# A change to a kernel

A Trainium2 kernel in raw Bass. Each change is traced through the code before it is run; then its result is given, and at the end why.

## The inputs

From the reference program:

~~~python
D_MODEL = 1024
BATCH = 1
SEQ = 256
DEPTH = 2
GRID_W = 64
N_BRANCH = 4
BRANCH_W = 256
HEAD_DIM = 64
ATT_HEADS = 4
ATT_KV_HEADS = 2
ATT_BLOCK = 128
ROPE_THETA = 10000.0
QK_EPS = 1e-6
RW_HEADS = 4
RW_DECAY_LORA = 64
RW_A_LORA = 64
RW_G_LORA = 128
RW_GN_EPS = 64e-5
RW_SIZES = (BRANCH_W, BRANCH_W, BRANCH_W, RW_DECAY_LORA, RW_DECAY_LORA, RW_A_LORA, RW_G_LORA)
RW_COLS = sum(RW_SIZES)
S5_GROUP = 16
S5_GROUPS = BRANCH_W // S5_GROUP
S5_STATE = 64
ML_HEADS = 4
ML_CHUNK = 64
ML_CONV_W = 5
IN_SIZES = (ATT_HEADS * HEAD_DIM, ATT_KV_HEADS * HEAD_DIM, ATT_KV_HEADS * HEAD_DIM, RW_COLS, BRANCH_W,
            2 * BRANCH_W, BRANCH_W, 2 * ML_HEADS, 2 * ML_HEADS, BRANCH_W)
IN_COLS = sum(IN_SIZES)
D_FF = 2816
N_EXPERTS = 8
TOP_K = 2
D_FF_EXPERT = 3584
N_DENSE = (DEPTH + 1) // 2
N_MOE = DEPTH // 2
ALPHA = (2 * DEPTH) ** 0.25
BETA = (8 * DEPTH) ** -0.25
LN_EPS = 1e-5
kernel_name = 'hybrid_gated_parallel_encoder'
~~~

The reference program's inputs, by name, type and shape:

~~~text
x: float32 [1, 256, 1024]
w_in: float32 [2, 1024, 2896]
b_in: float32 [2, 2896]
att_gq: float32 [2, 64]
att_gk: float32 [2, 64]
rw_mix: float32 [2, 2, 1088]
rw_w0: float32 [2, 2, 256]
rw_w2: float32 [2, 2, 64, 256]
rw_a0: float32 [2, 256]
rw_a2: float32 [2, 64, 256]
rw_g2: float32 [2, 128, 256]
rw_kk: float32 [2, 256]
rw_ka: float32 [2, 256]
rw_rk: float32 [2, 4, 64]
rw_ln_g: float32 [2, 256]
rw_ln_b: float32 [2, 256]
s5_lam_re: float32 [2, 2, 16, 64]
s5_lam_im: float32 [2, 2, 16, 64]
s5_log_dt: float32 [2, 2, 16]
s5_b_re: float32 [2, 16, 64, 16]
s5_b_im: float32 [2, 16, 64, 16]
s5_c_re: float32 [2, 2, 16, 16, 64]
s5_c_im: float32 [2, 2, 16, 16, 64]
s5_d: float32 [2, 256]
s5_glu_w: float32 [2, 256, 256]
s5_glu_b: float32 [2, 256]
ml_conv_w: float32 [2, 5, 512]
ml_conv_b: float32 [2, 512]
ml_ib: float32 [2, 2, 4]
ml_fb: float32 [2, 2, 4]
w_gate: float32 [2, 4, 1024, 1024]
b_gate: float32 [2, 4, 1024]
w_branch: float32 [2, 4, 256, 1024]
w_out: float32 [2, 1024, 1024]
ln1_g: float32 [2, 1024]
ln1_b: float32 [2, 1024]
ffn_w1: float32 [1, 1024, 2816]
ffn_w3: float32 [1, 1024, 2816]
ffn_w2: float32 [1, 2816, 1024]
moe_router: float32 [1, 1024, 8]
moe_w1: float32 [1, 8, 1024, 3584]
moe_w3: float32 [1, 8, 1024, 3584]
moe_w2: float32 [1, 8, 3584, 1024]
ln2_g: float32 [2, 1024]
ln2_b: float32 [2, 1024]
~~~

## The kernel

This version passes the check below. Parts that the changes do not touch are left out, as marked.

~~~python
from contextlib import ExitStack
import numpy as np
import concourse.bass as bass
from concourse import mybir
from concourse.alu_op_type import AluOpType as ALU
F32 = mybir.dt.float32
I32 = mybir.dt.int32
U32 = mybir.dt.uint32
ACT = mybir.ActivationFunctionType
AX = mybir.AxisListType.X
P = 128
T = 256
# ... lines 13 to 18 left out
HD = 64
CH = 64
NCH = T // CH
# ... lines 22 to 26 left out
CAP = 88
# ... lines 28 to 57 left out
for _name, _n in [("ident", P), ("mean64", P), ("sum64", P), ("rot", P), ("cos", T), ("sin", T), ("cmask", 4 * CH),
                  ("lmask", 12 * CH), ("reset", T), ("trow", T), ("win", 2 * 3 * P), ("before", P), ("ones", P),
                  ("cap", CAP), ("eye64", CH), ("e8", NE), ("eps", 8), ("resid", 2 * P)]:
    CO[_name] = (sum(n for _, n in CO.values()), _n)
NCO = sum(n for _, n in CO.values())
def constants():
# ... lines 64 to 68 left out
    put("ident", np.eye(P))
# ... lines 70 to 86 left out
    j, i = (p % CH)[:, None], np.arange(CH)[None, :]
    put("cmask", np.concatenate([j < i, j <= i, j > i, j >= i], 1))
    lm = []
    for d in range(2):
        for lev in range(6):
            s = 1 << lev
# ... lines 93 to 96 left out
    put("reset", np.broadcast_to((t % CH != 0), (P, T)))
# ... lines 98 to 114 left out
def encoder(nc, A):
    with ExitStack() as ctx:
# ... lines 117 to 120 left out
        banks = [ctx.enter_context(nc.psum_tensor(f"bank{i}", [P, 512], F32)) for i in range(8)]
# ... lines 122 to 156 left out
        ident = C("ident")
        EPS6, EPSG, EPSL, HALFPI = (C("eps", k, 1) for k in range(4))
        S = {n: sem(n) for n in (
# ... lines 160 to 163 left out
            "rw_sq", "rw_ss", "rw_bonus", "rw_V", "rw_cum", "rw_exp", "rw_feat", "rw_tok", "rw_M", "rw_CT", "rw_P",
# ... lines 165 to 182 left out
        def stepper(eng, own):
            def step(ins, name=None, hold=True):
                name = name or own
                inc(ins, name)
                if hold:
                    eng.wait_ge(S[name], issued[name])
# ... lines 189 to 193 left out
        def add_unit(key, src, shape):
# ... lines 195 to 197 left out
            dst = slot(u)[:, 0:n].rearrange(f"p ({' '.join(names)}) -> p {' '.join(names)}",
                                            **dict(zip(names, shape)))
            units[key] = u
            stream.append((key, src, dst))
        first_ff = {}
        for L in range(DEPTH):
            for k, (j, n) in enumerate(IN_UNITS):
# ... lines 205 to 234 left out
        rw_AR = area(6400, 4, NCH, 2, CH)
        rw_BT, rw_KT = area(8448, 4, T), area(9472, 4, T)
        rw_tot, rw_etot = area(10496, 4, NCH), area(10512, 4, NCH)
        rw_Bt, rw_Kt, rw_Vt = area(10528, 4, NCH, HD), area(11552, 4, NCH, HD), area(12576, 2, NCH, HD)
        rw_MM = area(13088, 4, NCH, 4, CH)
        rw_X, rw_XT = area(17184, 16, CH), area(18208, 16, CH)
# ... lines 241 to 245 left out
        rw_yc, rw_q, rw_bon = area(8960, 2, T), area(9472, 2, T), area(9984, 2, T)
        s5_fr, s5_rn = area(0, 4, T), area(1536, 4, T)
        s5_bu = area(2560, S5T, 2, T)
        s5_zr, s5_zi, s5_t1, s5_t2 = (area(8704 + 1024 * k, 4, T) for k in range(4))
        s5_cos, s5_sin = [[area(6656 + 1024 * k, 4, T), brT.rearrange("p a b t -> p (a b) t")[:, 4 * k:4 * k + 4, :]]
                          for k in range(2)]
        s5_pr = [area(12800 + 1024 * k, 4, T) for k in range(4)]
        s5_cc = area(16896, 3, 512)
        s5_scratch = area(1024, 512)
        s5_q = s5_tab
        s5_y, s5_g, s5_u = area(4096, 2, T), area(4608, 2, T), area(5120, 2, T)
        ml_y, ml_th = area(0, 4, T), area(1536, 4, T)
        ml_row = [area(T * k, T) for k in range(4)] + [brT[:, 3, k, :] for k in range(2)] \
            + [area(1536 + T * k, T) for k in range(5)]
        ml_col = ml_tab[:, 0:64].rearrange("p (a b) -> p a b", a=4)
        ml_em = ml_tab[:, 64:80].rearrange("p (a b) -> p a b", a=4)
        ml_qk = proj[:, MQ0:MQ0 + 4, 2:2 + T]
        ml_vt = area(16160, TT, 4, HD + 1)
        ml_S = area(13088, 2, 2, T)
        ml_E, ml_W = area(14112, 2, 2, T), area(15136, 2, 2, T)
        ml_h, ml_so, ml_dn = area(17184, TT, W), area(3328, 2, T), area(17696, 8)
        mg_t, mg_t0 = area(18816, 512), area(3840, 512)
        merged = x_tok.rearrange("p a d -> p (a d)").rearrange("p (k t) -> p k t", k=KT)
        gate_old = proj[:, 0:14, :].rearrange("p a b -> p (a b)")[:, 0:7 * 512].rearrange("p (c n) -> p c n", c=7)
        def gate_chunk(br, k):
            if br == 2:
                return merged[:, 2 * k:2 * k + 2, :].rearrange("p a b -> p (a b)")
            if br == 1:
                return gate_old[:, k, :]
            if k < 2:
                return gate_more[:, k * 512:(k + 1) * 512]
            if br:
                return gate_old[:, k + 2, :]
            return gate_old[:, 6, :] if k == 2 else brT[:, 2, :, :].rearrange("p a b -> p (a b)")
        def gates_done(L, br, k):
            return 16 * L + GATES.index((br, k)) + 1
        def sums_done(L, br, k):
            return 16 * L + 4 * BRANCHES.index(br) + k + 1
        extra = [area(UNIT * k, UNIT) for k in range(EX_RING - RING)]
        ln_gb = area(9216, 2, D)
        ln_bs, ln_mv, ln_rstd = area(11264, TT, 2, 6), area(11288, TT, 2), area(11292, TT)
        ff_sl, ff_h = area(11300, 2, T), area(11812, 4, T)
        xg, xg_next = area(12836, KT, CAP), area(13604, KT, CAP)
        ys_part, x_cols, y_cols = area(14372, 2 * P), area(14628, TT, 2 * P), area(15140, 2, P)
        ys = area(12836, D)
        sel, selw, selwT = area(15396, TT, CAP), area(18640, TT, P), area(15780, T)
        ro = area(16036, 40, 16)
        logitsT = area(16800, T)
        yT = area(17100, 2, KT, CAP)
        z_sum = xT.rearrange("p k t -> p (k t)").rearrange("p (a d) -> p a d", a=TT)
        nine = [area(16676 + 20 * k, TT, NE + 2) for k in range(3)]
        rank9, choice9, weight9 = (a[:, :, 0:NE + 1] for a in nine)
        def resid(doubled):
            return C("resid", P * doubled, P)
        XT_READY = ("xT_ready", "xT_ready_dve")
# ... lines 301 to 307 stand in the diff
        FINAL_BANK = (4, 5, 7, 3)
        BLOCKS = EX_STEPS // EX_RING
        HIDDEN_BANK, HIDDEN_LAST = (0, 1, 0, 1, 0, 1, 4), (3, 3, 2, 2, 2, 2, 7)
        ACTIVE_H = ff_h.rearrange("p a b -> p (a b)")[:, 0:EX_RING * CAP].rearrange("p (a b) -> p a b", a=EX_RING)
        ex_slot, ex_loaded = [], []
        for m in range(EX_RING):
            if m < len(extra):
                ex_slot.append(extra[m])
                ex_loaded.append((extra_loaded[m], 0))
            else:
                u = first_ff[1] + m - len(extra)
                ex_slot.append(slot(u))
                ex_loaded.append((slot_loaded[u % RING], slot_uses(u) - 1))
        @block.tensor
        def _(pe):
            def open_bank(name, release):
                n = len(jobs)
                if n >= RB:
                    pe.wait_ge(S[jobs[n - RB][0]], jobs[n - RB][1])
                count = 1 + sum(r == release for r, _ in jobs)
                jobs.append((release, count))
                job_at[name] = n
                return banks[n % RB]
            def fill(ins):
                inc(ins, "bank_filled")
            mm = nc.tensor.matmul
            def unit_ends(key, name):
                unit_end[units[key]] = (name, issued[name])
            def transposed_x(call, ready):
                b = []
                for tt in range(TT):
                    ready(tt)
                    for g in range(4):
                        if tt == 0:
                            b.append(open_bank(("xT", call, g), XT_READY[g % 2]))
                        for k in range(2):
                            last = nc.tensor.transpose(b[g][:, k * T + tt * P:k * T + (tt + 1) * P],
                                                       x_tok[:, tt, (2 * g + k) * P:(2 * g + k + 1) * P], ident)
                        if tt == TT - 1:
                            fill(last)
            def residual(bank, tt, hf, doubled):
                for q in range(4):
                    last = mm(bank[:, q * P:(q + 1) * P], xT[:, 4 * hf + q, tt * P:(tt + 1) * P], resid(doubled),
                              start=(q == 0), stop=False, skip_group_check=True)
                return last
            def project(L):
                j = 0
                for k, (j0, n) in enumerate(IN_UNITS):
                    w = unit_wait(pe, ("in", L, k))
                    for i in range(n):
                        if j % 2 == 0:
                            b = open_bank(("in", L, j // 2), "p_ready")
                        for kt in range(KT):
                            if j == 0 and kt % 2 == 0:
                                wait_xT(pe, 2 * L, kt // 2)
                            last = mm(b[:, (j % 2) * T:(j % 2 + 1) * T], w[:, i, kt * P:(kt + 1) * P], xT[:, kt, :],
# ... lines 364 to 371 left out
                        if bank_full and j // 2 == S5_BU_AT:
                            s5_inputs(L)
                        if bank_full and j // 2 in S5_READ_AT:
                            s5_read(L, S5_READ_AT[j // 2])
# ... lines 376 to 382 left out
            def rotations(L):
# ... lines 384 to 389 left out
                for tt in range(TT):
                    last = nc.tensor.transpose(b[:, tt * P:(tt + 1) * P], proj[:, V0, 2 + tt * P:2 + (tt + 1) * P],
                                               ident)
                fill(last)
            def attention(L):
# ... lines 395 to 401 left out
                    fill(last)
                gate(L, 2, 3)
                for n in range(4):
                    pe.wait_ge(S["at_p"], 4 * L + n + 1)
                    b = open_bank(("pT", L, n), "at_pT")
                    for st in range(2):
                        for tt in range(TT):
                            last = nc.tensor.transpose(b[:, st * T + tt * P:st * T + (tt + 1) * P],
                                                       at_p[:, n, tt, st * P:(st + 1) * P], ident)
                    fill(last)
                pe.wait_ge(S["at_v"], L + 1)
                for n in range(4):
                    h = 64 * (n % 2)
                    pe.wait_ge(S["at_pT"], 4 * L + n + 1)
                    b = open_bank(("att", L, n), "at_done")
                    for st in range(2):
                        last = mm(b[h:h + HD, 0:T], at_v[:, st, h:h + HD], at_pT[:, n, st, :],
                                  start=(st == 0), stop=(st == 1))
                    fill(last)
            def two(b):
                return b[:, :].rearrange("p (a b) -> p a b", a=2)
            def rwkv(L):
                branch(L, 2, range(4))
                pe.wait_ge(S["rw_shift"], L + 1)
                b = open_bank(("rwa", L), "rw_ta")
                for q in range(2):
                    last = mm(two(b)[:, q, :], M("a2", q * P, P)[0:64], rw_sh[0:64, 8, :], start=True, stop=True)
                fill(last)
                pe.wait_ge(S["rw_th"], L + 1)
                for d in range(2):
                    b = open_bank(("rww", L, d), "rw_tw")
                    for q in range(2):
                        last = mm(two(b)[:, q, :], M("w2", q * P, P)[64 * d:64 * d + 64],
                                  rw_sh[64 * d:64 * d + 64, 6, :], start=True, stop=True)
                    fill(last)
                for q in range(2):
                    b = open_bank(("rwV", L, q), "rw_V")
                    for ch in range(NCH):
                        for h in (0, 64):
                            last = mm(b[h:h + 64, ch * 64:(ch + 1) * 64], rw_sh[h:h + 64, 4 + q, ch * CH:(ch + 1) * CH],
                                      ident[h:h + 64, h:h + 64], start=True, stop=True)
                    fill(last)
                pe.wait_ge(S["rw_sq"], L + 1)
                b = open_bank(("rwss", L), "rw_ss")
                fill(mm(b[:, :], C("sum64"), rw_gate2(), start=True, stop=True))
                pe.wait_ge(S["rw_sg"], L + 1)
                b = open_bank(("rwg", L), "rw_gate")
                for q in range(2):
                    last = mm(two(b)[:, q, :], M("g2", q * P, P), rw_sh[:, 7, :], start=True, stop=True)
                fill(last)
                gate(L, 0, 0)
                pe.wait_ge(S["rw_bonus"], L + 1)
                b = open_bank(("rwb", L), "dve_freed")
                fill(mm(b[:, :], C("sum64"), rw_bonus_in(), start=True, stop=True))
# ... lines 456 to 469 stand in the diff
                        for c in range(2):
                            ch = 2 * cp + c
                            for k, src in enumerate((rw_BT, rw_KT)):
                                for h in (0, 64):
                                    last = mm(b[h:h + 64, (2 * c + k) * P:(2 * c + k + 1) * P],
                                              src[h:h + 64, dp, ch * CH:(ch + 1) * CH],
                                              rw_AR[h:h + 64, dp, ch, :, :].rearrange("p a b -> p (a b)"),
# ... lines 477 to 482 stand in the diff
                        ml_rows(L)
                    for d in range(2):
                        n = 12 * L + 2 * lev + d
                        pe.wait_ge(S["rw_CT"], n + 1)
                        if lev:
                            pe.wait_ge(S["rw_X"], 10 * L + 2 * (lev - 1) + d + 1)
                        b = open_bank(("rwP", L, lev, d), "rw_P" if lev else "rw_X")
                        for m in range(8):
                            for h in (0, 64):
                                x = rw_X[h:h + 64, 8 * d + m, :] if lev else ident[h:h + 64, h:h + 64]
                                last = mm(b[h:h + 64, m * 64:(m + 1) * 64], rw_CT[h:h + 64, 8 * d + m, :], x,
                                          start=True, stop=True)
                        fill(last)
                    for d in range(2):
                        if lev == 0:
                            continue
                        n = 12 * L + 2 * lev + d
                        pe.wait_ge(S["rw_P"], n - 2 * L - 1)
                        pe.wait_ge(S["rw_XT"], n - 1)
                        if lev < 5:
                            b = open_bank(("rwQ", L, lev, d), "rw_X")
                            for m in range(8):
                                for h in (0, 64):
                                    last = mm(b[h:h + 64, m * 64:(m + 1) * 64], rw_XT[h:h + 64, 8 * d + m, :],
                                              rw_P[h:h + 64, 8 * d + m, :], start=True, stop=True)
                            fill(last)
                        b = open_bank(("rwQT", L, lev, d), "rw_XT")
                        for m in range(8):
                            for h in (0, 64):
                                last = mm(b[h:h + 64, m * 64:(m + 1) * 64], rw_P[h:h + 64, 8 * d + m, :],
                                          rw_XT[h:h + 64, 8 * d + m, :], start=True, stop=True)
                        fill(last)
                pe.wait_ge(S["rw_tok"], 8 * (L + 1))
                pe.wait_ge(S["rw_XT"], 12 * (L + 1))
                for s in range(NCH):
                    lanes = [(dp, (s if dp < 2 else NCH - 1 - s), h) for dp in range(4) for h in (0, 64)]
                    rw_S = rw_S2[:, s % 2, :, :]
                    pe.wait_ge(S["rw_S"], NCH * L + s + 1)
                    b = open_bank(("rwZ", L, s), "rw_Z")
                    for dp, ch, h in lanes:
                        o = b[h:h + 64, dp * 64:(dp + 1) * 64]
                        mm(o, rw_AR[h:h + 64, dp, ch, 0, :], rw_S[h:h + 64, dp, :], start=True, stop=False)
                        last = mm(o, rw_MM[h:h + 64, dp, ch, 2, :], rw_Vt[h:h + 64, dp % 2, ch, :], start=False, stop=True)
                    fill(last)
                    pe.wait_ge(S["rw_Z"], NCH * L + s + 1)
                    b = open_bank(("rwU", L, s), "rw_U")
                    for dp, ch, h in lanes:
                        last = mm(b[h:h + 64, dp * 64:(dp + 1) * 64], rw_XT[h:h + 64, dp * 4 + ch, :],
                                  rw_Z[h:h + 64, dp, :], start=True, stop=True)
                    fill(last)
                    pe.wait_ge(S["rw_U"], NCH * L + s + 1)
                    if s < NCH - 1:
                        b = open_bank(("rwS", L, s), "dve_freed")
                        for dp, ch, h in lanes:
                            o = b[h:h + 64, dp * 64:(dp + 1) * 64]
                            mm(o, rw_Bt[h:h + 64, dp, ch, :], rw_U[h:h + 64, dp, :], start=True, stop=False)
                            last = mm(o, rw_Kt[h:h + 64, dp, ch, :], rw_Vt[h:h + 64, dp % 2, ch, :], start=False,
# ... lines 540 to 542 left out
                    for dp, ch, h in lanes:
                        o = b[h:h + 64, dp * 64:(dp + 1) * 64]
                        mm(o, rw_S[h:h + 64, dp, :], rw_AR[h:h + 64, dp, ch, 1, :], start=True, stop=False)
                        mm(o, rw_U[h:h + 64, dp, :], rw_MM[h:h + 64, dp, ch, 1, :], start=False, stop=False)
                        last = mm(o, rw_Vt[h:h + 64, dp % 2, ch, :], rw_MM[h:h + 64, dp, ch, 3, :], start=False,
# ... lines 548 to 550 left out
            def rwkv_mean(L):
                pe.wait_ge(S["rw_Y"], NCH * (L + 1))
# ... lines 553 to 562 left out
            def s5_inputs(L):
                pe.wait_ge(S[("pm_loaded", "pm2_loaded")[L]], 16)
                pe.wait_ge(S["p_ready"], 12 * L + 1)
                for i in range(S5T):
                    h = 32 * (i % 4)
                    b = open_bank(("bu", L, i), "s5_bu")
                    for k, name in enumerate(("bre", "bim")):
# ... lines 570 to 600 left out
            def ml_rows(L):
                pe.wait_ge(S["ml_rows"], L + 1)
                b = open_bank(("mlT", L), "ml_col")
                for k, row in enumerate((6, 7, 8, 9)):
                    for tt in range(TT):
                        last = nc.tensor.transpose(b[:, k * 16 + tt * 8:k * 16 + tt * 8 + 8],
                                                   ml_row[row][0:8, tt * P:(tt + 1) * P], ident[0:8, 0:8])
                fill(last)
            def mlstm(L):
                rwkv_mean(L)
                b = open_bank(("mlv", L), "ml_v")
                for tt in range(TT):
                    for ct in range(2):
                        last = nc.tensor.transpose(b[:, tt * W + ct * P:tt * W + (ct + 1) * P],
                                                   proj[:, MV0 + ct, 2 + tt * P:2 + (tt + 1) * P], ident)
                fill(last)
                pe.wait_ge(S["ml_qk"], L + 1)
                def scores(h):
# ... lines 619 to 625 left out
                    for d in range(2):
                        r = 4 * d + h
                        last = mm(two(b)[:, d, :], ident[0:8, r:r + 1].to_broadcast([8, P]), ml_row[4 + d][0:8, :],
# ... lines 629 to 654 left out
                for ct in range(2):
                    for tt in range(TT):
                        last = nc.tensor.transpose(b[:, ct * T + tt * P:ct * T + (tt + 1) * P],
                                                   ml_h[:, tt, ct * P:(ct + 1) * P], ident)
# ... lines 659 to 742 left out
            def router():
# ... lines 744 to 751 left out
                for tt in range(TT):
                    last = nc.tensor.transpose(b[:, tt * NE:(tt + 1) * NE], logitsT[0:NE, tt * P:(tt + 1) * P],
                                               ident[0:NE, 0:NE])
# ... lines 755 to 762 left out
            def experts():
# ... lines 764 to 777 left out
                def turn_y(bank, at, src, dts):
                    for n, dt in enumerate(dts):
                        last = nc.tensor.transpose(bank[0:CAP, at + n * P:at + (n + 1) * P], src[:, dt, :], ident)
                    return last
                def turn(bank, at, src):
                    for c in range(0, P, STRIP):
                        last = mm(bank[c:c + STRIP, at:at + P], src[:, c:c + STRIP], ident, start=True, stop=True)
# ... lines 785 to 845 left out
                total = lambda k: mm(banks[FINAL_BANK[k]][:, :], ident, z_sum[:, k // 2, (k % 2) * 512:(k % 2 + 1) * 512],
# ... lines 847 to 894 left out
        def bank_of(eng, key):
            n = job_at[key]
            eng.wait_ge(S["bank_filled"], n + 1)
            return banks[n % RB]
# ... lines 899 to 903 left out
        def _(act):
            step = stepper(act, "act_step")
            f = nc.scalar.activation
            def read_xT(call):
                for g in (0, 2):
                    b = bank_of(act, ("xT", call, g))
                    if call == 0:
                        ins = nc.scalar.copy(xT[:, 2 * g:2 * g + 2, :], two(b))
# ... lines 912 to 916 left out
                    step(ins, "xT_ready", hold=False)
            def gate(L, br, k):
# ... lines 919 to 925 left out
                step(ins, "mg_gate", hold=False)
            def project(L):
                act.wait_ge(S["pads_zeroed"], L + 1)
                for k in range((NTILE + 1) // 2):
# ... lines 930 to 934 left out
                    step(ins, "p_ready", hold=False)
                    if k == S5_BU_AT:
                        for i in range(S5T):
                            b = bank_of(act, ("bu", L, i))
                            step(nc.scalar.copy(s5_bu[:, i, :, :], two(b)), "s5_bu", hold=False)
                    if k in S5_ANGLE_AT:
                        s5_angles(L, S5_ANGLE_AT[k])
                act.wait_ge(S["p_ready"], 12 * (L + 1))
            def attention(L):
# ... lines 944 to 948 left out
                for n in range(4):
# ... lines 950 to 954 left out
                    step(ins, "at_exp", hold=False)
                gate(L, 2, 3)
                for n in range(4):
                    b = bank_of(act, ("pT", L, n))
                    step(nc.scalar.copy(at_pT[:, n, :, :], two(b)), "at_pT", hold=False)
# ... lines 960 to 962 left out
                    act.wait_ge(S["s5_par"], 3 * L + 1)
                    step(f(q(1), V("ldt", 0, 16), ACT.Exp), "s5_mag")
                if part == 1:
                    act.wait_ge(S["s5_par"], 3 * L + 2)
                    step(f(q(5), q(2), ACT.Exp), "s5_mag")
                    act.wait_ge(S["s5_par"], 3 * L + 3)
                    step(f(q(9), q(8), ACT.Sin, scale=3.14159250), "s5_mag")
                    step(f(q(11), q(8), ACT.Abs), None)
                    step(f(q(10), q(11), ACT.Sin, scale=-3.14159250, bias=HALFPI), "s5_mag")
            def beside(L, lev):
                r = ml_row
                if lev == 1:
                    act.wait_ge(S["ml_conv"], L + 1)
                    step(f(flat(ml_th), flat(ml_y), ACT.Tanh, scale=0.5), "ml_tanh")
                    step(f(ml_so, proj[:, MO0:MO0 + 2, 2:2 + T], ACT.Tanh, scale=0.5), "ml_o", hold=False)
                if lev == 2:
                    act.wait_ge(S["ml_f"], L + 1)
                    step(f(r[2][0:8, :], r[1][0:8, :], ACT.Abs))
                    step(f(r[2][0:8, :], r[2][0:8, :], ACT.Exp, scale=-1.0))
                    step(f(r[2][0:8, :], r[2][0:8, :], ACT.Ln, bias=C("eps", 4, 1)[0:8]), "ml_ln")
                if lev == 5:
                    act.wait_ge(S["ml_col"], L + 1)
                    step(f(ml_em[:, :, :], ml_col[:, :, 8:12], ACT.Exp, scale=-1.0), "ml_em")
            def rwkv(L):
                act.wait_ge(S["rw_shift"], L + 1)
                step(f(rw_sh[:, 6, :], rw_sh[:, 6, :], ACT.Tanh), "rw_th")
                step(f(rw_sh[:, 7, :], rw_sh[:, 7, :], ACT.Tanh, scale=0.5), "rw_tg")
                act.wait_ge(S["at_done"], 4 * (L + 1))
                act.wait_ge(S["rw_kk"], L + 1)
                step(f(flat(rw_cin)[:, 0:512], flat(rw_kk), ACT.Square), "rw_sq")
                b = bank_of(act, ("rwa", L))
                for q in range(2):
                    ins = f(rw_a[:, q, :], two(b)[:, q, :], ACT.Tanh, scale=0.5, bias=small[:, 48 + q:49 + q])
                step(ins, "rw_ta")
                for d in range(2):
                    b = bank_of(act, ("rww", L, d))
                    for q in range(2):
                        ins = f(rw_cex[:, 2 * d + q, :], two(b)[:, q, :], ACT.Tanh, scale=0.5,
                                bias=small[:, 50 + 2 * d + q:51 + 2 * d + q])
                    step(ins, "rw_tw")
                for q in range(2):
                    b = bank_of(act, ("rwV", L, q))
                    step(nc.scalar.copy(rw_Vt[:, q, :, :].rearrange("p a b -> p (a b)"), b[:, 0:T]), "rw_V")
                b = bank_of(act, ("rwss", L))
                step(f(rw_AR.rearrange("p a b c d -> p (a b c d)")[:, 0:512], b[:, :], ACT.Sqrt), "rw_ss")
                b = bank_of(act, ("rwg", L))
                step(nc.scalar.copy(flat(rw_gate), b[:, :]), "rw_gate")
                gate(L, 0, 0)
                gate(L, 0, 1)
                act.wait_ge(S["rw_cum"], L + 1)
                for dp in range(4):
                    v = lambda a: a[:, dp, :].rearrange("p (c t) -> p c t", c=NCH)
                    f(rw_AR[:, dp, :, 0, :], v(rw_cex), ACT.Exp)
                    f(rw_AR[:, dp, :, 1, :], v(rw_cin), ACT.Exp)
# ... lines 1017 to 1027 stand in the diff
                        if lev == 0:
                            continue
                        b = bank_of(act, ("rwP", L, lev, d))
                        step(nc.scalar.copy(flat(rw_P[:, 8 * d:8 * d + 8, :]), b[:, :]), "rw_P")
                    beside(L, lev)
                for s in range(NCH):
                    b = bank_of(act, ("rwZ", L, s))
                    step(nc.scalar.copy(flat(rw_Z), b[:, 0:T]), "rw_Z")
                    b = bank_of(act, ("rwU", L, s))
                    step(nc.scalar.copy(flat(rw_U), b[:, 0:T]), "rw_U")
            def s5_angles(L, n):
                act.wait_ge(S["s5_fr"], 4 * L + n + 1)
                step(f(flat(s5_rn), flat(s5_fr), ACT.Abs), None)
                if n >= 2:
                    act.wait_ge(S["s5_prod"], 4 * L + n - 1)
                    act.wait_ge(S["s5_prod2"], 4 * L + n - 1)
                step(f(flat(s5_cos[n % 2]), flat(s5_rn), ACT.Sin, scale=-6.2831850, bias=HALFPI), "s5_cos", hold=False)
                step(f(flat(s5_sin[n % 2]), flat(s5_fr), ACT.Sin, scale=6.2831850), "s5_sin")
            def s5_end(L):
                step(f(at_sq, proj[:, Q0:Q0 + 3, 2:2 + T], ACT.Square), "at_sq")
                gate(L, 2, 0)
                b = bank_of(act, ("ms", L, 0))
                step(f(flat(at_rs[:, 0:2, :]), b[:, :], ACT.Ln, bias=EPS6), "act_freed")
                b = bank_of(act, ("ms", L, 1))
                step(f(at_rs[:, 2, :], b[:, 0:T], ACT.Ln, bias=EPS6), "act_freed")
                step(f(flat(at_rs), flat(at_rs), ACT.Exp, scale=-0.5), "at_rs")
                gate(L, 2, 1)
                b = bank_of(act, ("v", L))
                step(nc.scalar.copy(flat(at_v), b[:, 0:T]), "at_v")
                act.wait_ge(S["s5_poly"], L + 1)
                step(f(flat(s5_g), flat(s5_g), ACT.Tanh, scale=0.7978845608028654), "s5_th")
                gate(L, 2, 2)
                b = bank_of(act, ("glu", L))
                for k in range(2):
                    ins = f(s5_u[:, k, :], two(b)[:, k, :], ACT.Tanh, scale=0.25, bias=small[:, 56 + k:57 + k])
                step(ins, "s5_glu")
            def mlstm(L):
                act.wait_ge(S["rw_yc"], L + 1)
                step(f(flat(rw_q), flat(rw_yc), ACT.Square), "rw_ysq")
                b = bank_of(act, ("mlv", L))
                for tt in range(TT):
                    ins = nc.scalar.copy(ml_vt[:, tt, :, 0:HD],
                                         b[:, tt * W:(tt + 1) * W].rearrange("p (h c) -> p h c", h=4))
                step(ins, "ml_v", hold=False)
                b = bank_of(act, ("rwvar", L))
                step(f(flat(rw_q), b[:, :], ACT.Ln, bias=EPSG), "act_freed")
                step(f(flat(rw_q), flat(rw_q), ACT.Exp, scale=-0.5), "rw_rs")
                def scaled(h):
                    b = bank_of(act, ("mlS", L, h))
                    if h >= 2:
                        act.wait_ge(S["ml_W"], 4 * L + h - 1)
                    step(f(ml_S[:, h % 2, :, :], two(b), ACT.Copy, scale=1.0 / 32), "ml_S", hold=False)
                def weights(h):
                    act.wait_ge(S["ml_D"], 4 * L + h + 1)
                    e = ml_E.rearrange("p a b c -> p (a b c)")
                    step(f(e, e, ACT.Exp), "ml_E", hold=False)
# ... lines 1084 to 1093 left out
            def norm(k, scale):
                f(small[:, 60:61], C("ones", 0, 1), ACT.Sqrt)
                for tt in range(TT):
                    act.wait_ge(S["ln_sum"], TT * k + tt + 1)
                    step(f(ln_rstd[:, tt:tt + 1], ln_mv[:, tt, 1:2], ACT.Sqrt,
                           bias=C("eps", 5, 1) if scale == 0.5 else EPSL), "ln_sd", hold=False)
# ... lines 1100 to 1114 left out
            def experts():
                act.wait_ge(S["z_filled"], 4)
                for k in range(4):
                    nc.scalar.copy(z_sum[:, k // 2, (k % 2) * 512:(k % 2 + 1) * 512], banks[4 + k][:, :])\
# ... lines 1119 to 1122 left out
                with act.Fori(0, passes) as ps:
                    for e in range(NE):
# ... lines 1125 to 1127 left out
                        for s in range(EX_STEPS):
                            b = s // EX_RING
                            if s % EX_RING == 0:
# ... lines 1131 to 1133 left out
                                nc.scalar.copy(x_cols, x_tok[:, :, 2 * P * b:2 * P * (b + 1)])\
# ... lines 1135 to 1137 left out
                                nc.scalar.copy(y_cols[:, :, 0:CAP], yT[:, 1 - e % 2, 2 * b:2 * b + 2, :])\
# ... lines 1139 to 1148 left out
                nc.scalar.copy(ys[0:CAP, 0:512], banks[0][0:CAP, :]).then_inc(S["ys_lo"], 1)
# ... lines 1150 to 1179 left out
        def _(dve):
            step = stepper(dve, "dve_step")
            tt_, ts, stt, cp = (nc.vector.tensor_tensor, nc.vector.tensor_scalar, nc.vector.scalar_tensor_tensor,
# ... lines 1183 to 1189 left out
            def rotate(L):
                for n, (a, m) in enumerate(((0, 2), (2, 1))):
# ... lines 1192 to 1209 left out
            def attention_out(L):
                for n in range(4):
                    h = 64 * (n % 2)
                    b = bank_of(dve, ("att", L, n))
                    step(cp(brT[h:h + 64, 0, n // 2, :], b[h:h + 64, 0:T]), "at_done")
# ... lines 1215 to 1271 left out
            def beside(L, lev):
                r = [x[0:8, :] for x in ml_row]
                taps = ((0, 1), (2, 3, 4), (), (), (), ())[lev]
                for k in taps:
                    for j in range(4):
                        src = proj[:, MQ0 + j, k:k + T]
                        w = V("convw", 5 * j + k)
                        if k == 0:
                            ins = ts(ml_y[:, j, :], src, w, V("convb", j), ALU.mult, ALU.add)
                        else:
                            ins = stt(ml_y[:, j, :], src, w, ml_y[:, j, :], ALU.mult, ALU.add)
                    step(ins, "ml_conv" if k == 4 else None)
                if lev == 2:
# ... lines 1285 to 1288 left out
                if lev == ROWS_LEVEL:
# ... lines 1290 to 1302 left out
                if lev == 4:
                    b = bank_of(dve, ("mlT", L))
                    for k in range(4):
                        d = k % 2
                        dst = ml_col[:, :, 8 * (k // 2) + 2 * d:8 * (k // 2) + 2 * d + 2].rearrange("p h t -> p t h")
                        ins = cp(dst, b[:, k * 16:(k + 1) * 16].rearrange("p (t r) -> p t r", t=2)[:, :, 4 * d:4 * d + 4])
                    step(ins, "ml_col")
            def rwkv(L):
# ... lines 1311 to 1347 left out
                for dp in range(4):
                    ins = nc.vector.tensor_tensor_scan(rw_cin[:, dp, :], C("reset"), rw_cex[:, dp, :], 0.0,
                                                       ALU.mult, ALU.add)
                step(ins)
                chunked = lambda a: a.rearrange("p q (c t) -> p q c t", c=NCH)
                step(cp(rw_tot, chunked(rw_cin)[:, :, :, CH - 1]))
                step(tt_(flat(rw_cex[:, 0:2, :]), flat(rw_cin[:, 0:2, :]), flat(rw_cex[:, 0:2, :]), ALU.subtract))
                for q in (2, 3):
                    ins = tt_(chunked(rw_cin)[:, q, :, :], bc(rw_tot[:, q, :], 2, CH), chunked(rw_cin)[:, q, :, :],
# ... lines 1357 to 1359 left out
                step(cp(flat(rw_cex[:, 2:4, :]), flat(rw_cin[:, 2:4, :])))
                step(cp(flat(rw_cin[:, 2:4, :]), flat(rw_kt_tmp())), "rw_cum")
                dve.wait_ge(S["rw_exp"], L + 1)
                for d in range(2):
                    r = slice(2 * d, 2 * d + 2)
                    tt_(flat(rw_KT[:, r, :]), flat(rw_BT[:, r, :]), flat(rw_kp), ALU.mult)
                    for q in range(2):
                        v = lambda a: a[:, q, :].rearrange("p (c t) -> p c t", c=NCH)
                        tt_(rw_AR[:, 2 * d + q, :, 0, :], rw_AR[:, 2 * d + q, :, 0, :], v(rw_kk), ALU.mult)
                        tt_(rw_AR[:, 2 * d + q, :, 1, :], rw_AR[:, 2 * d + q, :, 1, :], v(R_), ALU.mult)
                for d in range(2):
                    r = slice(2 * d, 2 * d + 2)
                    ins = tt_(flat(rw_BT[:, r, :]), flat(rw_BT[:, r, :]), flat(rw_a), ALU.mult)
                step(ins, "rw_feat")
                for dp in range(4):
                    for c2 in range(2):
                        b = bank_of(dve, ("rwM", L, dp, c2))
                        mask = C("cmask", 2 * CH * (dp // 2), 2 * CH)
                        step(tt_(rw_MM[:, dp, 2 * c2:2 * c2 + 2, :, :].rearrange("p c (k a) t -> p (c k) (a t)", k=2),
                                 b[:, :].rearrange("p (m c) -> p m c", m=4), bc(mask, 1, 4), ALU.mult), "rw_M",
                             hold=False)
                dve.wait_ge(S["rw_M"], issued["rw_M"])
                for lev in range(6):
                    for d in range(2):
                        dst = rw_CT[:, 8 * d:8 * d + 8, :]
                        src = rw_MM[:, 2 * d:2 * d + 2, :, 0, :].rearrange("p q c t -> p (q c) t")
                        step(tt_(dst, src, bc(C("lmask", (6 * d + lev) * CH, CH), 1, 8), ALU.mult), "rw_CT")
                    beside(L, lev)
                    for d in range(2):
                        if lev == 0:
                            eye, r = bc(C("eye64"), 1, 8), slice(8 * d, 8 * d + 8)
                            b = bank_of(dve, ("rwP", L, lev, d))
# ... lines 1392 to 1394 left out
                        if lev < 5:
                            b = bank_of(dve, ("rwQ", L, lev, d))
                            x = flat(rw_X[:, 8 * d:8 * d + 8, :])
                            step(tt_(x, b[:, :], x, ALU.add), "rw_X")
                        b = bank_of(dve, ("rwQT", L, lev, d))
# ... lines 1400 to 1402 left out
                for s in range(NCH):
                    ch = (s, NCH - 1 - s)
                    if s < NCH - 1:
# ... lines 1406 to 1408 left out
                        for d in range(2):
                            ins = tt_(new[:, 2 * d:2 * d + 2, :], rw_T[:, 2 * d:2 * d + 2, :],
                                      bc(rw_etot[:, 2 * d:2 * d + 2, ch[d]], 2, HD), ALU.mult)
                        step(ins, "rw_S")
                    b = bank_of(dve, ("rwY", L, s))
                    for d in range(2):
                        y = rw_Y[:, :, ch[d] * CH:(ch[d] + 1) * CH]
                        src = b[:, d * P:(d + 1) * P].rearrange("p (q t) -> p q t", q=2)
                        ins = cp(y, src) if s < 2 else tt_(y, src, y, ALU.add)
# ... lines 1418 to 1434 left out
            def rw_kt_tmp():
                return rw_KT[:, 0:2, :]
# ... lines 1437 to 1450 left out
            def s5(L):
                q = lambda k: s5_q[:, k, :]
                for n in range(4):
# ... lines 1454 to 1460 left out
                    step(tt_(s5_t1, br, cos, ALU.mult), hold=False)
# ... lines 1462 to 1471 left out
                    step(ins, "s5_z", hold=False)
# ... lines 1473 to 1548 left out
            def read_xT(call):
                for g in (1, 3):
                    b = bank_of(dve, ("xT", call, g))
                    if call == 0:
                        ins = cp(xT[:, 2 * g:2 * g + 2, :], two(b))
# ... lines 1554 to 1558 left out
                    step(ins, "xT_ready_dve", hold=False)
            def products(L, br, quarters):
                for k in quarters:
                    b = bank_of(dve, ("br", L, br, k))
                    dve.wait_ge(S["mg_gate"], gates_done(L, br, k))
                    dst = flat(merged[:, 2 * k:2 * k + 2, :])
                    t = mg_t if br else mg_t0
                    step(stt(dst if br == 2 else t, gate_chunk(br, k), 1.0, b[:, :], ALU.add, ALU.mult), "mg_sum")
                    if br != 2:
                        step(tt_(dst, dst, t, ALU.add), "mg_done" if br == NBR - 1 else None)
# ... lines 1569 to 1572 left out
            def norm(k, sums, scale, name=None):
                for tt in range(TT):
                    for hf in range(2):
                        step(nc.vector.bn_stats(ln_bs[:, tt, hf, :], sums(tt, hf)), hold=hf == 1)
# ... lines 1577 to 1579 left out
                    for hf in range(2):
                        step(ts(x_tok[:, tt, hf * 512:(hf + 1) * 512], sums(tt, hf), ln_mv[:, tt, 0:1],
                                ln_rstd[:, tt:tt + 1], ALU.subtract, ALU.mult), name, hold=False)
                if k == 3:
                    dve.wait_ge(S["lnp_loaded"], 16)
                    dve.wait_ge(S["dve_step"], issued["dve_step"])
                    for tt in range(TT):
                        for hf in range(2):
                            o = slice(hf * 512, (hf + 1) * 512)
                            step(tt_(x_tok[:, tt, o], x_tok[:, tt, o], ln_gb[:, 0, o], ALU.mult))
                            step(tt_(x_tok[:, tt, o], x_tok[:, tt, o], ln_gb[:, 1, o], ALU.add), "ln_done",
                                 hold=False)
# ... lines 1592 to 1596 left out
            def dense():
                for s in range(4):
                    gate_hidden(s, s, T, banks[s % 2])
                for s in range(4, FF_STEPS):
# ... lines 1601 to 1604 left out
                    if s in S5_TABLES_AT:
                        s5_tables(1, S5_TABLES_AT.index(s))
# ... lines 1607 to 1609 left out
            def router():
# ... lines 1611 to 1613 left out
                step(cp(logitsT[0:NE, :], b[0:NE, 0:T]), "ro_logits", hold=False)
                b = bank_of(dve, ("logits",))
                step(cp(R(1), b[:, 0:16]), "dve_freed")
# ... lines 1617 to 1620 left out
                step(cp(R(3), ro_idx[:, :, :].rearrange("p a b -> p (a b)")))
# ... lines 1622 to 1635 left out
                step(cp(R(10), b[:, 0:16]))
# ... lines 1637 to 1640 left out
                step(cp(n_pass[:, :], R(11)[:, 1:2]), "passes_ready", hold=False)
                for dst, src in ((rank9, R(10)), (choice9, R(0)), (weight9, R(8))):
                    cp(dst[:, :, 0:NE], w2_(src))
                    ins = cp(dst[:, :, NE:NE + 1], w2_(src)[:, :, 0:1])
                step(ins)
                step(ts(rank9[:, :, NE:NE + 1], rank9[:, :, NE:NE + 1], float(CAP), None, ALU.subtract))
            def experts():
# ... lines 1648 to 1659 left out
                def normed(dst, kt, src):
                    return ts(dst[:, kt, :], src, ln_cols[:, 2, 0, kt:kt + 1], ln_cols[:, 2, 1, kt:kt + 1], ALU.mult,
                              ALU.add)
                def expert(it, e):
# ... lines 1664 to 1666 left out
                    for s in range(EX_STEPS):
# ... lines 1668 to 1670 left out
                        if s == 1:
                            dve.wait_ge(S["selw_turned"], it + 1)
                            cp(selwT[0:CAP, :], banks[6][0:CAP, 0:T]).then_inc(S["wT_ready"], 1)
                        if s == 2:
                            choose(e + 1)
                        if i == 3:
                            dve.wait_ge(S["y_turned"], at + b + 1)
                            cp(ys_part[0:CAP, :], banks[6][0:CAP, 2 * P:4 * P]).then_inc(S["ys_ready"], 1)
# ... lines 1679 to 1686 left out
                        if b == BLOCKS - 1:
                            dve.wait_ge(S["xg_ready"], KT * it + 2 * KT)
                            cp(flat(xg), flat(xg_next)).then_inc(S["xg_moved"], 1)
# ... lines 1690 to 1696 left out
                        for hf in range(2):
                            src, dst = banks[2 + hf][:, 0:4 * CAP], flat(y[:, 4 * hf:4 * hf + 4, :])
                            ins = tt_(dst, src, dst, ALU.add) if b else cp(dst, src)
# ... lines 1700 to 1720 left out
                cp(selwT[0:CAP, :], banks[6][0:CAP, 0:T]).then_inc(S["wT_ready"], 1)
                dve.wait_ge(S["yT_turned"], 2)
                cp(ys[0:CAP, 512:D], banks[1][0:CAP, :]).then_inc(S["ys_hi"], 1)
# ... lines 1724 to 1752 left out
        def _(sp):
            def load(u, end=None):
                _, src, dst = stream[u]
# ... lines 1756 to 1758 left out
                sp.dma_start(dst, src).then_inc(slot_loaded[u % RING], 16)
# ... lines 1760 to 1780 left out
            def expert_unit(steps, s, src):
                sp.wait_ge(S["unit_used"], steps + (used_before["experts"] + s - EX_RING + 1))
                sp.dma_start(ex_slot[s % EX_RING], src).then_inc(ex_loaded[s % EX_RING][0], 16)
# ... lines 1784 to 1803 left out
        def _(pool):
# ... lines 1805 to 1808 left out
            def s5(L):
# ... lines 1810 to 1822 left out
                for n in range(4):
# ... lines 1824 to 1828 left out
                    step(nc.gpsimd.tensor_tensor(s5_pr[2], s5_sin[n % 2], s5_zr, ALU.mult), "s5_prod2", hold=False)
# ... lines 1830 to 1889 left out
    for L in range(DEPTH):
# ... lines 1891 to 1955 left out
~~~

## The check

Each version is built for the chip and then run in the instruction-level simulator with its race detector on. The run must end, and the outputs must be finite and agree with the reference within bounds. A version can fail by a data race, a semaphore race, a deadlock, NaN or inf, wrong values, a read of memory that it has not written, or a refusal by the build. The simulator fills memory that was never written with NaN and refuses most reads of bytes that still belong to an earlier tile. The race detector takes semaphore waits and drains, with what follows from them, as order. Queue order serves between TensorE's matmuls and transposes, except in the row-tile case below; on another engine it does not order a compute instruction's write after an earlier compute instruction's read, whatever the distance. It also counts as data races, when nothing orders them, two engines on one PSUM bank and 32-partition quadrant, reads included; two matmuls from different row tiles of one tiling mode into one bank and quadrant; and two Pool instructions in which different Q7 cores both read or both write the same 16 partitions, the cores being counted from each operand's start partition. A wait on an engine's compute instruction covers its earlier compute instructions. Most reads of SBUF or PSUM bytes last written under another tensor's name are refused, padding included.

## Change 1, to the kernel above

~~~diff
--- before.py
+++ after.py
@@ -301,7 +301,7 @@
         def wait_xT(eng, call, g):
             eng.wait_ge(S[XT_READY[g % 2]], 2 * call + g // 2 + 1)
         FILL_GATES = {1: (0, 3), 2: (1, 0), 3: (1, 1), 4: (1, 2), 5: (1, 3)}
-        ROWS_LEVEL = 3
+        ROWS_LEVEL, TOKENS_LEVEL = 3, (1, 2)
         S5_BU_AT, S5_READ_AT, S5_ANGLE_AT = 1, {5: 0, 8: 1, 11: 2}, {1: 0, 3: 1, 6: 2, 9: 3}
         S5_TABLES_AT, S5_WEIGHTS_AT = (4, 7, 12), 16
         BRANCH_DONE = [("at_done", 4), ("rw_done", 1), ("s5_done", 1), ("ml_done", 1)]
@@ -456,14 +456,6 @@
                 gate(L, 0, 1)
                 gate(L, 0, 2)
                 pe.wait_ge(S["rw_feat"], L + 1)
-                for k, src in enumerate((rw_BT, rw_KT)):
-                    for dp in range(4):
-                        b = open_bank(("rwt", L, k, dp), "rw_tok")
-                        for ch in range(NCH):
-                            for h in (0, 64):
-                                last = mm(b[h:h + 64, ch * 64:(ch + 1) * 64], src[h:h + 64, dp, ch * CH:(ch + 1) * CH],
-                                          ident[h:h + 64, h:h + 64], start=True, stop=True)
-                        fill(last)
                 for dp in range(4):
                     for cp in range(2):
                         b = open_bank(("rwM", L, dp, cp), "rw_M")
@@ -477,6 +469,14 @@
                                               start=True, stop=True)
                         fill(last)
                 for lev in range(6):
+                    if lev in TOKENS_LEVEL:
+                        k = TOKENS_LEVEL.index(lev)
+                        for dp in range(4):
+                            b = open_bank(("rwt", L, k, dp), "rw_tok")
+                            for cp in range(2):
+                                last = nc.tensor.transpose(b[:, cp * P:(cp + 1) * P],
+                                                           (rw_BT, rw_KT)[k][:, dp, cp * P:(cp + 1) * P], ident)
+                            fill(last)
                     if lev in FILL_GATES:
                         gate(L, *FILL_GATES[lev])
                     if lev == ROWS_LEVEL + 1:
@@ -1017,11 +1017,16 @@
                 f(flat(rw_etot), flat(rw_tot), ACT.Exp)
                 step(f(flat(rw_BT), flat(rw_cin), ACT.Exp, scale=-1.0), "rw_exp")
                 gate(L, 0, 2)
-                for k, dst in enumerate((rw_Bt, rw_Kt)):
-                    for dp in range(4):
-                        b = bank_of(act, ("rwt", L, k, dp))
-                        step(nc.scalar.copy(dst[:, dp, :, :].rearrange("p a b -> p (a b)"), b[:, 0:T]), "rw_tok")
                 for lev in range(6):
+                    if lev in TOKENS_LEVEL:
+                        k = TOKENS_LEVEL.index(lev)
+                        for dp in range(4):
+                            b = bank_of(act, ("rwt", L, k, dp))
+                            for odd in (0, 64):
+                                for h in (0, 64):
+                                    ins = nc.scalar.copy((rw_Bt, rw_Kt)[k][h:h + 64, dp, odd // 64::2, :],
+                                                         b[odd:odd + 64, 0:T].rearrange("p (c t) -> p c t", c=2)[:, :, h:h + 64])
+                            step(ins, "rw_tok", hold=False)
                     for d in range(2):
                         if d == 0 and lev in FILL_GATES:
                             gate(L, *FILL_GATES[lev])
~~~

### Trace

1. The diff, hunk by hunk.
 - Constants: adds `TOKENS_LEVEL = (1, 2)` beside `ROWS_LEVEL`.
 - PE: removes the eight `("rwt", L, k, dp)` jobs between the `rw_feat` wait and the `rwM` jobs.
 - PE: puts the same eight jobs at levels 1 (k=0, rw_BT) and 2 (k=1, rw_KT), each as two 128x128 transposes instead of eight 64x64 products.
 - ACT: moves the eight evacuations into levels 1 and 2, four copies per bank, with one `rw_tok` increment and `hold=False`. Buffers are rw_Bt and rw_Kt.

2. Do the new transposes and copies give the old layout? Before, bank partition h+t, column 64*ch+c held feature h+c of token 64*ch+t, with t in 0..63. The copy kept it, so Bt[h+t, dp, ch, c] is feature h+c of that token. Now the transpose for `cp` puts token 128*cp+r on partition r and feature m at column 128*cp+m. With odd=0, h=0 the copy reads partitions 0:64, columns 0..63 and 128..191, and writes chunks `0::2`, which are 0 and 2: tokens 0..63 and 128..191. With odd=64, h=0 it reads partitions 64:128, tokens 64..127 and 192..255, and writes partitions 0:64, chunks 1 and 3. With odd=64, h=64 it reads columns 64..127 and 192..255 and writes partitions 64:128, chunks 1 and 3. With odd=0, h=64 chunks 0 and 2 of the upper head follow. The four copies cover all 4 chunks x 2 heads exactly once, with the old values.

3. Are the operands legal? The transpose input `(rw_BT, rw_KT)[k][:, dp, cp * P:(cp + 1) * P]` is [128,128] fp32, the output is 128 columns of one PSUM bank, and the two outputs fill columns 0..255 (1024 B of 2048 B). Both copy sides are [64, 2, 64]. ScalarE reads PSUM and writes SBUF in fp32. Two of the four copies start on input partition 64 and output partition 0, or the reverse. Each side takes its own start partition from dim 0, as the Trainium skill's SBUF page says of operands, and 64 partitions from 0 or 64 fit. The Trainium skill states no rule for ScalarE that both starts must match.

4. Does a tile-mode or accumulate-bit fault arise? The bank is written only by full-array transposes, so no two row tiles of one mode meet in it. The two transposes use disjoint columns and nothing accumulates across them; a later job in that bank begins with its own start. This closes on `b[:, cp * P:(cp + 1) * P]`.

5. Do the job counters still match? `open_bank` derives its count from the order of jobs per release name. For `rw_tok` in layer 0 the order is k=0, dp 0..3 giving 1..4, then k=1, dp 0..3 giving 5..8. ACT increments once per bank in that same order, reaching 8; layer 1 gives 9..16. The total job count per layer is unchanged. ACT finds banks through `job_at[key]`, so the moved positions are picked up with the same keys.

6. Can the single increment release a bank with copies still reading it? Only the fourth copy carries `rw_tok`. The check says a wait on an engine's compute instruction covers its earlier compute instructions, so a PE wait on that increment orders all four reads before reuse.

7. Does `hold=False` remove a needed order? The readers of rw_Bt and rw_Kt are the PE state products in the chunk scan. Before the scan stands `pe.wait_ge(S["rw_tok"], 8 * (L + 1))`: 8 at L=0 and 16 at L=1. The printed ACT code after these copies does not read rw_Bt or rw_Kt. Closed.

8. Is there a circular wait? At level 0 PE issues two rwP jobs, consumed by DVE. At level 1 PE opens four rwt banks, gate (0,3), then the rwP banks. ACT at level 1 takes rwt, then the gate at d=0, then rwP: the same order. The banks PE must reclaim were mostly rwM or level-0 rwP ones, freed by DVE with `rw_M` and `rw_X`. DVE finishes rwM before its level loop and level 0 without any token copy. At level 2 the four rwt banks come first on both sides, then gate (1,0), then rwP. Banks ahead of them are freed by ACT (`rw_P`, `mg_gate`) and DVE (`rw_X`, `rw_XT`) from level 1. ACT `beside(L, 1)` waits for `ml_conv`, which DVE issues in its level-1 `beside` before its rwQ bank. Level 5 and the scan carry no new job.

9. Does removing rwt before rwM lose an order? The `pe.wait_ge(S["rw_feat"], L + 1)` stays and covers both rw_BT and rw_KT for the late transposes. The rwM jobs now reclaim banks of earlier jobs, through (0,2), and ACT releases that gate after `rw_exp`, before its level loop. No loop forms.

10. Are rw_BT (8448..9471) and rw_KT (9472..10495) intact until level 2? Printed writers during levels 0 to 2 include ml_y (0..1023), ml_th (1536..2559), ml_so (3328..3839), the ml_row pieces (0..767), rw_X (17184..18207) and the token copies into rw_Bt and rw_Kt (10528..12575). None touches them. rw_yc, rw_q and rw_bon lie there, but rw_yc and rw_q belong to the stage after the scan. The areas of rw_CT, rw_P, rw_S2, rw_Z, rw_U and rw_Y are in left-out lines, and no printed line writes rw_bon. The printed areas leave 4352..6399, exactly 2048 columns, for two 1024-column tiles, but that placement is not printed. rw_Y, rw_Z and rw_U are written only in the scan, after PE has passed the `rw_tok` wait, so they are safe wherever they lie.

11. Are the rw_Bt and rw_Kt destinations (10528..12575) untouched until the scan? rw_tot and rw_etot end at 10527, rw_Vt starts at 12576 and rw_MM at 13088. The s5 areas over this span belong to another stage of the layer. No printed level-loop write lands there.

12. Weighing: layout, counts, bank order and the final wait all close. The riskiest new access is the late PE read of rw_BT and rw_KT during levels 1 and 2. Its start is closed by the `rw_feat` wait, and its consumer side by `pe.wait_ge(S["rw_tok"], 8 * (L + 1))`. The remaining doubt is an unprinted alias over those columns, above all rw_CT or the first rw_S2 fill, which would surface as a data race. The forecast is a pass.

Verdict before the run: it passes the check (chance of passing: 77 in 100).

### Result

The version failed with a data race.

~~~text
PsumBankConflict: PSUM bank conflict (core 0): PE WRITE(bank1) and the earlier DVE READ(bank1) both use PSUM bank 1, partitions 0-31, and nothing orders them: the earlier instruction is DVE instruction #276 and engine PE is only synchronized with DVE instructions through #275.
Prior Instruction I-7791 : DVE TensorTensor wait:S[bank_filled]>=80 out=[dt.float32@arena_set+18208:[[19328, 128], [1, 512]]] in=[dt.float32@bank1_set:[[512, 128], [1, 512]], dt.float32@arena_set+18208:[[19328, 128], [1, 512]]] op=AluOpType.add  update:S[rw_XT]++1
Current Instruction I-896 :  PE Matmult wait:S[rw_XT]>=1 out=[dt.float32@bank1_set:[[512, 128], [1, 128]]] in=[dt.float32@cst_set:[[4008, 128], [1, 128]], dt.float32@arena_set+10240:[[19328, 128], [1, 128]]] start_tensor_calc=True stop_tensor_calc=True is_transpose=True tile_size=(128, 128) tile_position=(0, 0) 
~~~

## Trying a fix

PE's transpose of `rw_KT` (arena column 10240, k=1, dp=3, cp=0, level 2) writes bank 1 after waiting only for `rw_XT` >= 1. DVE's `rwQT` read there waits for `bank_filled` >= 80, so it reads job 79 and starts at `rw_XT` column 18208: level 1, d=0. The release is wrong: the PE waits, and the final `12 * (L + 1)`, show two `rw_XT` increments at level 0, likely in the left-out DVE lines, while `open_bank` counts only the ten `rwQT` jobs. The true count is 3. Before the change, PE's `rw_XT` wait for `n - 1` covered this before reuse; four `rwt` jobs now reclaim the bank earlier, six jobs on. The repair must add two per layer so far. Doing so in `open_bank` mends all `rwQT` releases, both layers included.

~~~diff
--- before.py
+++ after.py
@@ -326,4 +326,6 @@
                     pe.wait_ge(S[jobs[n - RB][0]], jobs[n - RB][1])
                 count = 1 + sum(r == release for r, _ in jobs)
+                if release == "rw_XT":
+                    count += 2 * (name[1] + 1)
                 jobs.append((release, count))
                 job_at[name] = n
~~~

The release of each `rwQT` job becomes `12 * L + 2 * lev + d + 1`, the increment of its own read: 3 for the reported one, 24 for the last. DVE reaches it without the level-2 token banks, so no wait loop forms, and `rw_X`, `rw_P` and `rw_tok` already count one increment per job. What remains is an unprinted tile over `rw_BT` or `rw_KT` in levels 0 to 2, which would give wrong values. Chance of passing: 77 in 100.

The patched version passed the check.

The pass confirms that the missing order was the `rw_XT` release; it was not run on a chip. The patch cures the fault: the job that reuses an `rwQT` bank now waits for the read of that very `rwQT` job. PE and DVE lose only the forbidden overlap, and the change is kept whole. Not "four `rwt` jobs now reclaim the bank": the dp=3 job alone does. That level 0 gives two increments was read from printed waits; the DVE lines are left out.

## Why change 1 failed

A generated release must denote the increment made by the read of that very job or a later one, unless another wait orders that read before the bank is written again. Before the change, the bank came round again at level 2's first `rwQ` job. PE had by then passed `pe.wait_ge(S["rw_CT"], n + 1)`, and DVE's level-2 `rw_CT` follows its level-1 reads. The PSUM page of the Trainium skill makes a PE write and a DVE read in one bank and quadrant at once a collision, with an error and mostly wrong data for the reader.

The trace in hindsight. Step 5 asked "Do the job counters still match?" and recounted only `rw_tok`. Step 8 then said of the level-2 banks that they "are freed by ACT (`rw_P`, `mg_gate`) and DVE (`rw_X`, `rw_XT`) from level 1", assuming that the generated count denotes the matching read. Step 6 is right about the token banks' own release, but step 12 then counted "bank order" as closed although no step had recounted the release of the old job that each new token job displaces.

The printed waits give the contradiction: `pe.wait_ge(S["rw_XT"], n - 1)` and `12 * (L + 1)` ask for two more increments per layer than there are `rwQT` jobs. `RB` is not printed, but any ring of three to six banks brings the level-1, d=0 bank back at one of the four k=1 token jobs, before PE's level-2 `rw_CT` wait. Step 12 placed its doubt in an unprinted SBUF alias, the wrong memory. The layout work of steps 2 and 3 stands, since the patched version passes with it.

To carry over. When jobs are moved in a shared PSUM bank ring, recount the release semaphore of each displaced job against all of its increments, including those with no job. Where the count falls short, correct it, or find the other wait that protected the reuse and check that the moved jobs still come after it.
